# A change to a kernel

A Trainium2 kernel in raw Bass. Each change is traced through the code before it is run; then its result is given, and at the end why.

## The inputs

From the reference program:

~~~python
D_MODEL = 2048
BATCH = 1
SEQ = 256
DEPTH = 1
GRID_W = 64
CTX_LEN = 256
MIX_W = D_MODEL
GDN_W = MIX_W // 2
HYENA_W = MIX_W - GDN_W
GDN_HEADS = 8
GDN_HEAD_DIM = GDN_W // GDN_HEADS
GDN_CONV = 5
GDN_CHUNK = 64
HYENA_CONV = 3
HYENA_EMB = 33
HYENA_FILTER_W = 64
HYENA_DECAY_TARGET = 1e-2
HYENA_FAST_PCT = 0.3
HYENA_SLOW_PCT = 1.5
D_FF = ((8 * D_MODEL // 3 + 255) // 256) * 256
EPS = 1e-6
COL_K = 0
COL_V = COL_K + GDN_W
COL_Q = COL_V + GDN_W
COL_BETA = COL_Q + GDN_W
COL_Z = COL_BETA + 4 * GDN_HEADS
COL_HY = COL_Z + GDN_W
IN_COLS = COL_HY + 3 * HYENA_W
kernel_name = "hybrid_gdn_hyena_prefix_dit_block"
~~~

The reference program's inputs, by name, type and shape:

~~~text
x: float32 [1, 256, 2048]
c: float32 [1, 2048]
ctx: float32 [1, 256, 2048]
c_ctx: float32 [2048]
w_mod: float32 [1, 2048, 12288]
b_mod: float32 [1, 12288]
norm_pre_mix: float32 [1, 2048]
norm_post_mix: float32 [1, 2048]
norm_pre_ffn: float32 [1, 2048]
norm_post_ffn: float32 [1, 2048]
w_in: float32 [1, 2048, 7200]
conv_qkv: float32 [1, 5, 3072]
a_log: float32 [1, 2, 8]
dt_bias: float32 [1, 2, 8]
gdn_norm: float32 [1, 128]
conv_hy: float32 [1, 3, 3072]
conv_hy_b: float32 [1, 3072]
filt_w1: float32 [1, 33, 64]
filt_b1: float32 [1, 64]
filt_freq1: float32 [1, 64]
filt_w2: float32 [1, 64, 64]
filt_b2: float32 [1, 64]
filt_freq2: float32 [1, 64]
filt_w3: float32 [1, 64, 64]
filt_b3: float32 [1, 64]
filt_freq3: float32 [1, 64]
filt_w4: float32 [1, 64, 2048]
hyena_bias: float32 [1, 1024]
w_out: float32 [1, 2048, 2048]
w_gate: float32 [1, 2048, 5632]
w_up: float32 [1, 2048, 5632]
w_down: float32 [1, 5632, 2048]
~~~

## The kernel

This version passes the check below. Parts that the changes do not touch are left out, as marked.

~~~python
from contextlib import ExitStack
import numpy as np
import concourse.bass as bass
from concourse import mybir
F32 = mybir.dt.float32
F32R = mybir.dt.float32r
BF16 = mybir.dt.bfloat16
I32 = mybir.dt.int32
ALU = mybir.AluOpType
ACT = mybir.ActivationFunctionType
P = 128
D = 2048
KT_N = D // P
SEQ = 256
TOK = 512
CH = 128
NCHUNK = TOK // CH
HEADS = 8
# ... lines 19 to 30 left out
ORDER = ((2, 3, 0, 1), (3, 2, 1, 0))
# ... lines 32 to 40 left out
class Stream:
# ... lines 42 to 51 left out
    def tile(self, p, i, j):
        return p.base + p.n * i + j
    def gap(self, slots, t):
        return next((t - u for u in range(t - 1, -1, -1) if slots[u] == slots[t]), None)
    def free(self, slots, p, i, j):
# ... lines 57 to 60 left out
        return None if g is None else self.tile(p, i, j) - g + 1
# ... lines 62 to 69 left out
    def refill(self, p, i, j):
        if isinstance(i, int):
            t = self.tile(p, i, j)
            return [self.at(u) for u in range(t + 1, min(t + 4, self.total)) if self.release[u] == t]
        found = None
        for n in range(p.iters if p.joined else p.iters - 1):
            t = self.tile(p, n, j)
            ahead = [u - t for u in range(t + 1, min(t + 4, self.total)) if self.release[u] == t]
            if found is None:
                found = ahead
            if found != ahead:
                raise ValueError(f"{p.name}: tile {j} is followed by {found} and {ahead}")
        return [(p, i + (j + a) // p.n, (j + a) % p.n) for a in found]
    def landed(self, p, i, j):
        s = p.raw[j]
        before = sum(1 for t in range(p.base) if self.raw[t] == s)
# ... lines 86 to 103 left out
    C, S = np.cos(t * w), np.sin(t * w)
# ... lines 105 to 118 left out
def build(nc, A, out):
    ctx = ExitStack()
    with ctx:
# ... lines 122 to 140 left out
        modc = at("mod", 128, [P, 2, 96])
        bmod = at("bmod", 128.75, [P, 96])
        taps = at("taps", 129.125, [P, HEADS, 15])
        hytaps = at("hytaps", 129.625, [P, HEADS, 9])
        hybias = at("hy_biases", 129.90625, [P, HEADS, 3])
        small = at("small", 130, [P, 64])
        cvec = at("c_vec", 130.5, [P, 3, 2 * KT_N])
        hv = [at(f"head_vectors{u}", kb, [P, 7 * NCHUNK * 2]) for u, kb in enumerate((131, 205.0625))]
# ... lines 149 to 167 left out
        qT = at("q_T", G0_, [P, 2, P])
# ... lines 169 to 171 left out
        ktok, vtok, kT, qe = ([at(f"{n}{u}", G0_ + 14 + 8 * u + 2 * q, [P, NCHUNK, P]) for u in range(2)]
                              for q, n in enumerate(("k_tok", "v_tok", "k_T", "qe")))
        bZ = [at(f"Z{d}", G0_ + 30 + 2 * d, [P, NCHUNK, P]) for d in range(2)]
# ... lines 175 to 183 left out
        xc = at("xc", 156, [P, KT_N, TOK])
        xsq = [at(f"x_sq{u}", kb, [P, 4, TOK]) for u, kb in enumerate((188, 148))]
        rr = at("rms", 192, [P, 3, TOK])
        rows = at("mod_rows", 198, [P, TOK])
        cpad = at("c_padded", 201.0625, [P, KT_N, 32])
        sel = at("row_select", 203.0625, [P, 2])
        gw = at("w_gates", 120, [P, KT_N, 2, 16])
        gw_raw = at("w_gates_raw", 96, [P, KT_N, 4, 32])
# ... lines 192 to 198 stand in the diff
        mtile_o = [at(f"w_mod_tile_o{s}", 188 + 8 * s, [P, TILE]) for s in range(2)]
        macc_d = at("w_mod_sum_d", 22, [P, 512])
        mpiece_d = [at(f"w_mod_piece_d{s}", 24 + 2 * s, [P, 512]) for s in range(4)]
        gb = at("gate_rows", 158.0625, [P, 2, TOK])
        filt = at("filt", 8, [P, 2, 2 * HY_CH])
# ... lines 204 to 212 left out
        kri = at("k_re_im", 32, [P, KT_N, TOK])[:, :, SEQ:]
# ... lines 214 to 232 left out
        uh = at("ff_up", 122, [P, 2, SEQ])
# ... lines 234 to 240 left out
        G = [ctx.enter_context(nc.psum_tensor(f"g{i}", [P, 512], F32)) for i in range(6)]
        O = [ctx.enter_context(nc.psum_tensor(f"o{i}", [P, 512], F32)) for i in range(2)]
        H0, Hf = Phase("head0", 3, 1, [2, 1, 0], [0, 3, 0]), Phase("heads_first", 6, 1, [1, 0] * 3, [1, 0] * 3)
        H = Phase("heads", 12, 3, [1, 0] * 6, [1, 0] * 6, joined=True)
        HT = Phase("heads_tail", 11, 1, [1, 0] * 5 + [1], [1, 0] * 5 + [1])
# ... lines 246 to 249 left out
        DN = Phase("down", 44, 1, split=[1, 0] * 22, loads=[2 if q in (2, 5, 8) else 1 for q in range(DN_TILES)] * 4)
        st = Stream([H0, Hf, H, HT, W0, W, Fa0, Fa, Fb, DN])
        st.plan()
        N_CONST, N_HEAD_CONST = 2, 6
# ... lines 254 to 261 left out
        DNK = 11
        kri_d = nc.dram_tensor("k_re_im_spilled", (P, KT_N, SEQ), F32, kind="Internal").ap()
        landed = [sem(f"raw_landed{s}") for s in range(RAW_SLOTS)]
        hi_ready, lo_ready, w_used = sem("w_hi_ready"), sem("w_lo_ready"), sem("w_tile_used")
        head_consts_in = sem("head_consts_in")
        c_in, consts_in, res_in, stored = sem("c_in"), sem("consts_in"), sem("res_in"), sem("stored")
        x_in = [sem(f"x_in{j}") for j in range(4)]
        cs_ready, cs_act, xsq_done, xsum_done, xn_done = sem("c_ready"), sem("c_act"), sem("x_squared"), sem("x_summed"), sem("x_normed")
# ... lines 270 to 272 left out
        mod_used, rows_out, rows_t, mod_cols = sem("mod_tile_used"), sem("mod_rows_out"), sem("mod_rows_t"), sem("mod_cols")
# ... lines 274 to 278 left out
        gates_act, gates_dve, gates_t = sem("gates_act"), sem("gates_dve"), sem("gates_pe")
        gw_in, gw_packed, gparts, gparts_out, gsum = sem("gate_weights_in"), sem("gate_weights_packed"), sem("gate_parts"), sem("gate_parts_out"), sem("gates_summed")
        evac, taps_done, tanh_st, silu_done = sem("head_tile_out"), sem("conv_taps_done"), sem("conv_tanh"), sem("silu_done")
# ... lines 282 to 333 left out
        def tile_number(p, i, j):
            return st.tile(p, i, j)
# ... lines 336 to 354 left out
        BETA, HALF_BETA, EG, NEG_BETA_EG, E_REM, E_LAST, BETA_GAP = range(7)
        X, Y, Z, F, OO = G[0], G[1], G[2], (G[3], G[4]), G[5]
# ... lines 357 to 377 left out
        def split_hi(e, p, i, j):
            e.wait_ge(landed[p.raw[j]], st.landed(p, i, j))
            e.copy(whi[p.split[j]][:], raw[p.raw[j]][:]).then_inc(hi_ready, 1)
        def split_lo(e, p, i, j):
            e.wait_ge(hi_ready, st.tile(p, i, j) + 1)
            e.tensor_tensor(wlo[p.split[j]][:], raw[p.raw[j]][:], whi[p.split[j]][:].bitcast(F32),
                            ALU.subtract).then_inc(lo_ready, 1)
        def refill(e, split, p, i, j):
            e.wait_ge(w_used, st.tile(p, i, j) + 1)
            for u in st.refill(p, i, j):
                split(e, *u)
# ... lines 389 to 534 left out
        def uh_pe(pe, h, taps):
            pe.wait_ge(taps_done, taps)
# ... lines 537 to 541 left out
        def head_piece(pe, p, i, j, kind, k0, k1):
# ... lines 543 to 553 left out
            if k1 == KT_N:
                last.then_inc(w_used, 1)
# ... lines 556 to 608 left out
        def first_out_piece(pe, j, q):
# ... lines 610 to 620 left out
            if q == 3:
                last.then_inc(w_used, 1)
        def gates_pe(pe, slot):
            if slot == 1:
                pe.wait_ge(gates_dve, 2)
                for c in range(NCHUNK):
                    last = pe.transpose(G[0][:, c * 64:c * 64 + 48], gb[0:48, 0, c * P:(c + 1) * P], IDN[0:48, 0:48])
                last.then_inc(gates_t, 1)
            elif slot == 3:
                pe.wait_ge(gates_dve, 3)
                for d in range(2):
                    pe.matmul(G[1][:, d * 32:(d + 1) * 32], TRI[d], gt[:, :, 8 * d:8 * d + 8], start=True, stop=True)
                pe.matmul(G[2][:, 0:64], ONES, gt[:, :, :], start=True, stop=True).then_inc(gates_t, 1)
        def head_pe(pe, p, i, j0, g, u):
            def pr(n):
                t, q = (n // 8, n % 8) if n < 16 else (2 + (n - 16) // 4, (n - 16) % 4)
                w = 2 if n < 16 else 4
                head_piece(pe, p, i, j0 + t, HEAD_TILES[t], w * q, w * q + w)
            def inv(step):
                inverse_pe(pe, g, u, step)
            def scan(step):
                if not (isinstance(g, int) and g == 0):
                    scan_pe_(pe, g - 1, 1 - u, step)
            def uh():
                if not (isinstance(g, int) and g == 0):
                    uh_pe(pe, g - 1, taps_count(g - 1, 5))
            def mod():
                mod_column_sum(pe, 16 * g + 16, [macc_h], F[1])
            def late_row():
# ... lines 650 to 664 stand in the diff
                if n < 44:
                    head_piece(pe, HT, 0, n // 4, TAIL_TILES[n // 4], 4 * (n % 4), 4 * (n % 4) + 4)
                else:
                    first_out_piece(pe, n // 4 - 11, n % 4)
            def inv(step):
                inverse_pe(pe, g, u, step)
            def scan(step):
                scan_pe_(pe, g - 1, 1 - u, step)
            def scan2(step):
                scan_pe_(pe, g, u, step)
            def uh():
                uh_pe(pe, g - 1, taps_count(g - 1, 5))
# ... lines 677 to 682 left out
            uh(); pr(0); scan("z0"); pr(1); scan("s0"); inv("tok"); scan("k1"); pr(2); scan("z1"); inv("dec"); scan("s1")
            pr(3); scan("k2"); inv("dT"); pr(4); scan("z2"); pr(5); scan("s2"); pr(6); scan("k3"); inv("kT"); inv("qT"); pr(7)
            inv("kk"); scan("o2"); scan("z3"); pr(8); pr(9); inv("u"); scan("o3"); pr(10); inv("Y1"); pr(11); pr(12)
            inv("UT1"); pr(13); inv("DN2"); inv("Y2"); scan("tr"); pr(14); inv("UT2"); pr(15); inv("DN3"); inv("Y3")
            pr(16); inv("UT3"); pr(17); inv("DN4"); inv("Y4"); pr(18); inv("UT4"); pr(19); inv("DN5"); inv("Y5"); pr(20)
            inv("UT5"); pr(21); inv("DN6"); inv("Y6"); uh2(); pr(22); inv("UT6"); pr(23); hu(0); scan2("z0"); pr(24); scan2("s0"); hu(1)
            scan2("k1"); hu(2); scan2("z1"); pr(25); scan2("s1"); pr(26); hb(0); pr(27); scan2("k2"); pr(28); hu(3); pr(29)
# ... lines 690 to 693 left out
        def _(pe):
            def chunk(m, *between):
                for j in range(4):
                    t = 4 * m + j
                    s = MOD_SLOT[t]
                    pe.wait_ge(mod_landed[s], 16 * MOD_SLOT[:t + 1].count(s))
                    if j == 0 and m >= 2:
                        pe.wait_ge(rows_out, m - 1)
                    if t == 28:
                        pe.wait_ge(fl_act, 11)
                    for kk in range(4):
                        last = pe.matmul(mod_bank(m)[32 * kk:32 * kk + 32, :], cpad[:, 4 * j + kk],
                                         mraw[s][:, kk * 512:(kk + 1) * 512], start=(j == 0), stop=(j == 3))
                    last.then_inc(mod_used, 1)
                    if j == 0 and m:
                        rows_to_columns(m - 1)
                    if j < len(between):
                        between[j]()
# ... lines 712 to 718 left out
            def gates_part(i):
                if i == 0:
                    pe.wait_ge(gw_packed, 1)
                pe.wait_ge(h_hi, 4 * i + 4)
                for g in range(4):
                    last = pe.matmul(G[2][32 * g:32 * g + 32, :], gw[:, 4 * i + g].rearrange("p a r -> p (a r)"), xc[:, 4 * i + g], start=(i == 0), stop=(i == 3))
                last.then_inc(gparts, 1)
            def gates_sum():
                pe.wait_ge(gparts_out, 1)
                pe.matmul(G[2][0:64, :], gsel[:].rearrange("p a q r -> p (a q r)"), rr[:, 2], start=True, stop=True).then_inc(gsum, 1)
# ... lines 729 to 733 left out
            def squares_sum():
                pe.wait_ge(xsum_rows, 1)
                pe.matmul(G[2][:, :], ONES, rr[:, 2], start=True, stop=True).then_inc(xsum_done, 1)
# ... lines 737 to 749 left out
            def spin(n):
                for _ in range(n):
                    pe.matmul(G[5][:, :], ONES, sqt[:, 0:4 * P], start=True, stop=True)
# ... lines 753 to 757 left out
            def spectra(n0, n1):
                for n in range(n0, n1):
                    spectrum(n)
            def k_part(k0, k1):
                head_piece(pe, H0, 0, 0, "k", k0, k1)
            def v_part(k0, k1):
                head_piece(pe, H0, 0, 1, "v", k0, k1)
            def q_part(k0, k1):
                head_piece(pe, H0, 0, 2, "q", k0, k1)
            pe.wait_ge(c_in, 32)
            rates()
            mlp(0)
            mlp(1)
            pe.wait_ge(cs_ready, 1)
            chunk(0, lambda: (squares(0), squares(1), mlp(2)), lambda: (squares(2), spin(2), taps_(0, 3)),
                  lambda: (squares(3), squares_sum(), taps_(3, 8)))
# ... lines 774 to 794 stand in the diff
            first_chunk(3)
            q_part(12, KT_N)
            head_pe(pe, Hf, 0, 0, 0, 0)
            for i in range(H.iters):
                head_pe(pe, H, i, 0, 2 * i + 1, 1)
                head_pe(pe, H, i, 6, 2 * i + 2, 0)
            tail_pe(pe)
            def out_tile(j):
                pe.wait_ge(wo_free, j + 3)
                mm_term(pe, O[j % 2][:, :SEQ], W, 0, j, lambda k: mh[:, k], lambda k: ml[:, k], 0, 3 * KT_N).then_inc(w_used, 1)
# ... lines 805 to 831 left out
            def ff_tiles(p, i, m0, j0=0):
                for j in range(j0, 4):
                    b = (O[0], O[1], G[2], G[3])[j]
                    pe.wait_ge(hi_ready, st.tile(p, i, j) + 1)
# ... lines 836 to 838 left out
                    pe.wait_ge(lo_ready, st.tile(p, i, j) + 1)
                    for k in range(KT_N):
                        last = mm_lower(pe, b, p.split[j], k, h2h[:, k], k == KT_N - 1)
                    last.then_inc(w_used, 1)
            tile_ready(pe, Fa0, 0, 1)
            pe.wait_ge(ff_act, 1)
            for k in range(KT_N):
                pe.wait_ge(h2_lo, k + 1)
                for j in range(2):
                    last = mm_pair(pe, O[j], Fa0.split[j], k, h2[:, k], h2h[:, k], k == 0, k == KT_N - 1)
                    if k == KT_N - 1:
                        last.then_inc(w_used, 1)
# ... lines 851 to 855 left out
            for i in range(DN.iters):
                for j in range(DN.n):
# ... lines 858 to 872 left out
                    last.then_inc(w_used, 1)
# ... lines 874 to 883 left out
        def inverse_act(act, h, u, step):
# ... lines 885 to 891 left out
            elif step == "be":
                w_iv(act, h - 1, "A")
                for c in range(NCHUNK):
                    last = act.activation(bBeta[:, c], TRI[1], ACT.Identity, scale=hvv[u][:, BETA_GAP, c, 0:1],
                                          bias=hvv[u][:, BETA, c, 1:2])
# ... lines 897 to 934 left out
        def scan_act_(act, h, u, step):
# ... lines 936 to 942 left out
            for d in BOTH:
                w_sp(act, d, h, f"z{n}")
                if n < 3:
                    act.activation(vs[d][:], F[d][:, at_chunk(0)], ACT.Copy,
                                   scale=hvv[u][:, E_REM, ORDER[d][n], d:d + 1]).then_inc(scan_act[d], 1)
                if n >= 2:
                    act.copy(vt[d][:, 1], F[d][:, at_chunk(0)]).then_inc(scan_act[d], 1)
        def uh_act(act, h):
            act.wait_ge(uh_t, h + 1)
            act.copy(utok[:, :, bass.ds(h * P, P)], OO[:, 2 * P:4 * P].rearrange("p (t n) -> p t n", t=2)).then_inc(uh_out, 1)
# ... lines 953 to 955 left out
        def filter_evac(act, q):
            part, f, n = q // 4, (q // 2) % 2, q % 2
            act.wait_ge(fl_pe, 12 + q)
            act.copy(kri_f[part][:, f, 2 * n:2 * n + 2], G[3 + q % 3][:, :].rearrange("p (c n) -> p c n", c=2)).then_inc(fl_act, 1)
        @block.scalar
        def _(act):
# ... lines 962 to 967 left out
            act.activation(cvec[:, 1], cvec[:, 0], ACT.Tanh, scale=0.5).then_inc(cs_act, 1)
# ... lines 969 to 975 left out
            def rows_evac(m):
                act.wait_ge(mod_used, 4 * m + 4)
                if m:
                    act.wait_ge(rows_t, m)
                act.copy(rows[:], mod_bank(m)[:, :]).then_inc(rows_out, 1)
            def h_part(i):
                act.wait_ge(scal_ready, i + 1)
                for k in range(4 * i, 4 * i + 4):
                    act.activation(xc[:, k, 0:SEQ], xc[:, k, 0:SEQ], ACT.Identity, bias=modc[:, 0, k:k + 1],
                                   scale=scal[:, 0, 0, k:k + 1])
                act.drain()
                for k in range(4 * i, 4 * i + 4):
                    act.wait_ge(hx_ready, k + 1)
                    act.copy(hh[:, k], xc[:, k]).then_inc(h_hi, 1)
# ... lines 990 to 1002 left out
            act.activation(rr[:, 2], G[0][:, :], ACT.Copy, scale=1.0 / 32).then_inc(xsum_rows, 1)
# ... lines 1004 to 1013 left out
            filter_evac(act, 5)
            act.wait_ge(mod_used, 16)
            act.wait_ge(gw_in, 16)
            act.copy(gw[:], gw_raw[:, :, 0:2, 0:16]).then_inc(gw_packed, 1)
            split_hi(act, H0, 0, 0)
            filter_evac(act, 6)
# ... lines 1020 to 1046 stand in the diff
                    act.wait_ge(taps_done, taps_count(h - 1, t - 1))
                else:
                    wait_count(act, taps_done, taps_count(h - 2, 5))
                w_ip(act, h - 1, "tok")
                o, s = O[p.split[j] % 2], 1 if t == 2 else 2
                view = o[:, :s * SEQ].rearrange("p (s n) -> p s n", s=s)
                act.copy(pre[:, 0:s, 2:2 + SEQ], view)
                act.activation(silu[t][:], view, ACT.Copy, scale=middle).then_inc(evac, 1)
            def evac_z(p, i, j, h):
                tile_done(act, p, i, j)
                wait_count(act, zs_done, h)
                act.copy(zbuf[:], O[p.split[j]][:, :SEQ]).then_inc(evac, 1)
            def z_tanh_(p, i, j, h):
                act.wait_ge(evac, tile_number(p, i, j) + 1)
                w_ov(act, h - 1, "mix")
                act.activation(zs[:], zbuf[:], ACT.Tanh, scale=0.5).then_inc(z_tanh, 1)
            def evac_hy(p, i, j, taps_before, dst, middle, bias):
# ... lines 1064 to 1066 left out
                act.copy(pre[:, 0, 2:2 + SEQ], o)
                act.activation(dst, o, ACT.Identity, scale=middle, bias=bias).then_inc(evac, 1)
            def conv_tanh(h, t):
                act.wait_ge(taps_done, taps_count(h - 1, t))
                wait_count(act, silu_done, 3 * h + t)
                n = silu[t].shape[1]
                act.activation(th[:, 0:n], silu[t][:], ACT.Tanh, scale=0.5).then_inc(tanh_st, 1)
            def gates_act2():
                act.wait_ge(gates_dve, 4)
                act.activation(tabs[:, 4:6], tabs[:, 4:6], ACT.Exp)
# ... lines 1077 to 1093 stand in the diff
            def head_act(p, i, j0, g, u):
                def re(t):
                    refill(act, split_hi, p, i, j0 + t)
                def rp():
                    if not (isinstance(g, int) and g == 0):
                        act.wait_ge(w_used, st.tile(p, i, j0))
                        split_hi(act, p, i, j0 + 1)
                def mc():
                    act.drain()
                    act.copy(mct[:].unsqueeze(1), taps[:, bass.ds(g + 1, 1), 2:15:5])
                    act.copy(hmct[:, 0:3].unsqueeze(1), hytaps[:, bass.ds(g, 1), 1:9:3])
                    act.copy(hmct[:, 3:6].unsqueeze(1), hybias[:, bass.ds(g, 1), :])
                    act.drain()
                def ev(t):
                    if t < 3:
                        evac_qkv(p, i, j0 + t, g + 1, t, mct[:, t:t + 1])
# ... lines 1110 to 1123 left out
                def inv(step):
                    inverse_act(act, g, u, step)
                def scan(step):
                    if not (isinstance(g, int) and g == 0):
                        scan_act_(act, g - 1, 1 - u, step)
# ... lines 1129 to 1132 left out
            def tail_act():
# ... lines 1134 to 1155 left out
                def inv(step):
                    inverse_act(act, g, u, step)
                def scan(step):
                    scan_act_(act, g - 1, 1 - u, step)
                def scan2(step):
                    scan_act_(act, g, u, step)
                def mh_(h0, h1):
                    w_ov(act, h1 - 1, "mix")
                    tile_done(act, HT, 0, HT.n - 1)
                    act.copy(mh[:, h0:h1], mixf[:, h0:h1]).then_inc(mix_hi, 1)
                def yh(c):
                    tile_done(act, HT, 0, HT.n - 1)
                    act.wait_ge(hy_y, c + 1)
                    act.copy(mh[:, 8 + 2 * c:10 + 2 * c], x0[:, 2 * c:2 * c + 2]).then_inc(y_hi, 1)
                act.wait_ge(w_used, st.tile(HT, 0, 0))
# ... lines 1171 to 1193 left out
            def root_guess(summed, sums):
                act.wait_ge(summed, KT_N)
                act.activation(r2[:, 0], sums[:, :SEQ], ACT.Ln, bias=small[:, 9:10], scale=1.0 / D).then_inc(r_ln, 1)
                act.drain()
                act.activation(r2[:, 0], r2[:, 0], ACT.Exp, scale=-0.5).then_inc(r_exp, 1)
# ... lines 1199 to 1211 left out
            def res_squares(k0, k1):
                act.wait_ge(post1, k1)
                if k1 > 8:
                    act.wait_ge(s2_sum, k1 - 8)
                act.activation(xsq2[:, k0 % 8:(k1 - 1) % 8 + 1], xres[:, k0:k1], ACT.Square).then_inc(s2_sq, 1)
# ... lines 1217 to 1275 left out
        mulv, addv, subv = ALU.mult, ALU.add, ALU.subtract
# ... lines 1277 to 1452 left out
        def _(v):
# ... lines 1454 to 1469 left out
            def mod_columns(m):
                c0 = 4 * (m // 2) + 16 * (m % 2)
                v.wait_ge(rows_t, m + 1)
                v.tensor_reduce(modc[:, :, c0:c0 + 4], G[1][:, :].rearrange("p (b g r) -> p r b g", b=4, g=4)[:, 0:2],
                                mybir.AxisListType.X, addv).then_inc(mod_cols, 1)
# ... lines 1475 to 1477 left out
            def h_scales(i):
# ... lines 1479 to 1484 left out
                for k in range(4 * i, 4 * i + 4):
                    v.tensor_scalar(xc[:, k, SEQ:TOK], xc[:, k, SEQ:TOK], scal[:, 1, 0, k:k + 1], modc[:, 1, k:k + 1],
                                    mulv, addv).then_inc(hx_ready, 1)
# ... lines 1488 to 1499 left out
            v.tensor_scalar(rr[:, 1], G[2][:, :], 1.0 / D, EPS, mulv, addv)
            v.drain()
            newton(v, rr[:, 0], rr[:, 1], rr[:, 2])
            mod_columns(1)
            def x_normed(k0, k1):
                for k in range(k0, k1):
                    last = v.tensor_tensor(xc[:, k], xc[:, k], rr[:, 0], mulv)
# ... lines 1507 to 1510 left out
            mod_columns(2)
            h_rest(0)
            x_normed(8, KT_N).then_inc(xn_done, 1)
            mod_columns(3)
            h_scales(1)
# ... lines 1516 to 1524 stand in the diff
            h_scales(3)
            h_rest(3)
            v.drain()
# ... lines 1528 to 1538 stand in the diff
            def conv_qkv(p, i, j, t, taps_):
                v.wait_ge(evac, tile_number(p, i, j) + 1)
                n = silu[t].shape[1]
                conv(v, silu[t][:], pre[:, 0:n], lambda q: taps_[:, 5 * t + q:5 * t + q + 1], KW).then_inc(taps_done, 1)
            def conv_hy(p, i, j, dst, tap, first=None):
                v.wait_ge(evac, tile_number(p, i, j) + 1)
                last = conv(v, dst, pre[:, 0, 1:3 + SEQ], tap, HW_)
                if first is not None:
# ... lines 1547 to 1549 left out
            def conv_silu(h, t):
                v.wait_ge(tanh_st, 3 * h + (t + 1))
                n = silu[t].shape[1]
                v.scalar_tensor_tensor(out=silu[t][:], in0=th[:, 0:n], scalar=1.0, in1=silu[t][:],
                                       op0=addv, op1=mulv).then_inc(silu_done, 1)
            def z_silu(h):
                v.wait_ge(z_tanh, h + 1)
                v.scalar_tensor_tensor(out=zs[:], in0=zs[:], scalar=1.0, in1=zbuf[:], op0=addv, op1=mulv).then_inc(zs_done, 1)
            def gates_dve2(slot):
                if slot == 1:
                    v.wait_ge(gates_t, 1)
                    g0 = G[0][:, 0:256].rearrange("p (c n) -> p c n", c=NCHUNK)
                    v.tensor_copy(gt[:], g0[:, :, 32:48]).then_inc(gates_dve, 1)
                    v.tensor_copy(tabs[:, BETA], g0[:, :, 0:16])
                elif slot == 3:
                    v.tensor_copy(gtr[:, 0], gt[:])
                    v.drain()
                    v.tensor_tensor(gtr[:, 1], gt[:], gtr[:, 0].bitcast(F32), subv)
                    v.wait_ge(gates_t, 2)
                    v.tensor_copy(tabs[:, EG].rearrange("p c (d h) -> p d c h", d=2),
                                  G[1][:, 0:64].rearrange("p (d c h) -> p d c h", d=2, c=NCHUNK))
                    v.drain()
                    gl = G[2][:, 0:64].rearrange("p (c n) -> p c n", c=NCHUNK)
                    v.tensor_tensor(tabs[:, E_REM], gl, tabs[:, EG], subv)
                    v.tensor_copy(tabs[:, E_LAST], gl).then_inc(gates_dve, 1)
                elif slot == 5:
                    v.wait_ge(gates_act, 2)
                    v.scalar_tensor_tensor(out=tabs[:, NEG_BETA_EG], in0=tabs[:, NEG_BETA_EG], scalar=-1.0, in1=tabs[:, BETA],
                                           op0=mulv, op1=mulv)
                    v.tensor_scalar(tabs[:, HALF_BETA], tabs[:, BETA], 0.5, None, mulv)
# ... lines 1580 to 1598 stand in the diff
                    refill(v, split_lo, p, i, j0 + t)
                def rp():
                    if not (isinstance(g, int) and g == 0):
                        v.wait_ge(w_used, st.tile(p, i, j0))
                        split_lo(v, p, i, j0 + 1)
                def cc():
                    v.drain()
                    v.tensor_copy(ct[:].unsqueeze(1), taps[:, bass.ds(g + 1, 1), :])
                    v.tensor_copy(hct[:, 0:9].unsqueeze(1), hytaps[:, bass.ds(g, 1), :])
                    v.drain()
                def cv(t):
                    if t < 3:
                        conv_qkv(p, i, j0 + t, t, ct)
                    elif t == 4:
                        conv_hy(p, i, j0 + t, cx1[:], lambda q: hct[:, q:q + 1])
                    else:
                        conv_hy(p, i, j0 + t, cvh[:], lambda q: hct[:, 3 + q:4 + q], cx1[:])
                def sm(t):
                    conv_silu(g + 1, t)
                def zm():
                    z_silu(g)
                def at_():
                    attention_dve(v, g)
                def inv(step):
                    inverse_dve(v, g, u, step)
                def scan(step):
                    if not (isinstance(g, int) and g == 0):
                        scan_dve_(v, g - 1, 1 - u, step)
                def pc(k0, k1):
                    head_pieces(v, 0 if p is Hf else i + 1 - u, u, k0, k1)
                def mod():
                    modulation(v, g + 5, 1, g + 1, F[1])
# ... lines 1631 to 1644 stand in the diff
                def re(t):
                    refill(v, split_lo, HT, 0, t)
                def cv(t):
                    if t == 1:
                        conv_hy(HT, 0, t, cx1[:], lambda q: hytaps[:, g, q:q + 1])
                    elif t == 2:
                        conv_hy(HT, 0, t, cvh[:], lambda q: hytaps[:, g, 3 + q:4 + q], cx1[:])
                    else:
                        conv_hy(HT, 0, t, x0[:, t - 3], lambda q: hytaps[:, t - 3, 6 + q:7 + q])
                def zm():
                    z_silu(g)
                def at_():
                    attention_dve(v, g)
                def inv(step):
                    inverse_dve(v, g, u, step)
                def scan(step):
                    scan_dve_(v, g - 1, 1 - u, step)
# ... lines 1662 to 1675 left out
                def hy(c):
                    v.drain()
                    v.wait_ge(hy_b, c + 1)
                    v.tensor_tensor(x0[:, 2 * c:2 * c + 2], chunks_of(Z, 2), x0[:, 2 * c:2 * c + 2], mulv).then_inc(hy_y, 1)
# ... lines 1680 to 1686 left out
                v.wait_ge(w_used, st.tile(HT, 0, 0))
# ... lines 1688 to 1711 left out
            def split_half(s):
                p, i, j = third_ff
                v.wait_ge(hi_ready, st.tile(p, i, j) + 1)
# ... lines 1715 to 1737 left out
            for k in range(KT_N):
                v.scalar_tensor_tensor(out=xres[:, k], in0=ot[:, k], scalar=scal2[:, 0, k:k + 1], in1=xres[:, k],
                                       op0=mulv, op1=addv).then_inc(post1, 1)
# ... lines 1741 to 1743 left out
            def h2_rms(k0, k1):
                v.wait_ge(h2_s, k0 // 4 + 1)
                v.tensor_tensor(h2f[:, k0:k1], h2f[:, k0:k1], mid(r2[:, 0], k1 - k0), mulv).then_inc(h2_f, k1 - k0)
            def h2_rest(k0, k1):
                for k in range(k0, k1):
                    v.wait_ge(h2_hi, k + 1)
                    v.scalar_tensor_tensor(out=h2l[:, k], in0=h2f[:, k], scalar=modc[:, 0, 48 + k:49 + k],
                                           in1=h2h[:, k].bitcast(F32), op0=addv, op1=subv).then_inc(h2_lo, 1)
# ... lines 1752 to 1762 left out
            def ff_dve(p, i, m0, lo, l0):
                for u in range(2):
# ... lines 1765 to 1767 left out
                    v.tensor_tensor(gs[:, u], gate[:, :SEQ], gs[:, u], addv).then_inc(ff_gate, 1)
# ... lines 1769 to 1810 left out
            for m, b in enumerate(TURN_BANKS):
                v.wait_ge(dn_t, m + 1)
                for k in (2 * m, 2 * m + 1):
                    v.scalar_tensor_tensor(out=res[:, k], in0=b[:, (k % 2) * SEQ:(k % 2 + 1) * SEQ], scalar=scal2[:, 2, k:k + 1],
                                           in1=xres[:, k], op0=mulv, op1=addv).then_inc(fin, 1)
        @block.gpsimd
        def _(g):
# ... lines 1818 to 1829 left out
            g.dma_start(bmod[:], A["b_mod_t"]).then_inc(consts_in, 16)
            g.wait_ge(fl_dve, 11)
            g.memset(filt[0:1, 0, HY_CH:], 0.0).then_inc(filt_zero, 1)
            g.wait_ge(mod_used, 16)
            g.dma_start(small[32:48, 0:1], A["a_log_t"]).then_inc(head_consts_in, 16)
            g.dma_start(small[32:48, 1:2], A["dt_bias_t"]).then_inc(head_consts_in, 16)
            g.dma_start(taps[:], A["conv_qkv_t"]).then_inc(head_consts_in, 16)
            g.dma_start(hytaps[:], A["conv_hy_t"]).then_inc(head_consts_in, 16)
            g.dma_start(hybias[:], A["conv_hy_b_t"]).then_inc(head_consts_in, 16)
            g.dma_start(small[:, 2:3], A["gdn_norm_t"]).then_inc(head_consts_in, 16)
            g.wait_ge(mod_used, 32)
            for j in range(4):
                if j < 3:
                    g.wait_ge(h_lo, (8, 12, KT_N)[j])
                    g.wait_ge(gparts, (2, 3, 4)[j])
# ... lines 1845 to 1849 left out
            g.wait_ge(w_used, st.tile(H0, 0, 1) + 1)
# ... lines 1851 to 1868 left out
        def _(sp):
            def load(p, i, j):
                n = st.free(st.raw, p, i, j)
                if n is not None:
                    sp.wait_ge(lo_ready, n)
                if p is DN:
# ... lines 1875 to 1878 left out
                    while k0 < 4 * q + 4:
                        k1 = min(4 * q + 4, k0 // DNK * DNK + DNK)
# ... lines 1881 to 1887 left out
                sp.dma_start(raw[p.raw[j]][:], a[step * i + first[j]]).then_inc(landed[p.raw[j]], 16)
            def stream(p):
                if p.iters <= 2:
                    for i in range(p.iters):
                        for j in range(p.n):
                            if p is HT and j == 4:
                                sp.wait_ge(macc_used, HEADS - 1)
                                sp.dma_start(dft[:], A["c_dft"]).then_inc(dft_in, 16)
                                tile_done(sp, H, 2, 7)
                                sp.wait_ge(kri_out, 32)
                                sp.dma_start(kri, kri_d).then_inc(kri_in, 16)
                            if p is W and j == 2:
                                sp.wait_ge(hy_b, 4)
                            if p is Fa0 and j == 2:
                                tile_done(sp, HT, 0, HT.n - 1)
                                sp.wait_ge(hy_p, 8)
                                sp.dma_start(xres[:], A["xres_t"]).then_inc(res_in, 16)
                            load(p, i, j)
                else:
                    with sp.Fori(0, p.iters) as i:
                        for j in range(p.n):
                            load(p, i, j)
            def mod_load(t):
                s = MOD_SLOT[t]
                before = [u for u in range(t) if MOD_SLOT[u] == s]
                if before:
                    sp.wait_ge(mod_used, before[-1] + 1)
# ... lines 1915 to 1921 stand in the diff
                    sp.wait_ge(lo_ready, 2)
                sp.dma_start(mraw[s][:], A["w_mod_t"][4 * (t // 8) + 16 * (t // 4 % 2) + t % 4]).then_inc(mod_landed[s], 16)
            sp.dma_start(cvec[:, 0], A["c_t"]).then_inc(c_in, 16)
            sp.dma_start(sqt[:], A["c_sq"]).then_inc(c_in, 16)
            sp.wait_ge(c_in, 32)
            sp.wait_ge(filt_in, 16 * 3)
            def x_load(j):
                sp.dma_start(xc[:, 4 * j:4 * j + 4], A["xc_t"][:, 4 * j:4 * j + 4]).then_inc(x_in[j], 16)
            x_load(0)
            x_load(1)
            for t in range(32):
                mod_load(t)
                if t < 2:
                    x_load(t + 2)
                if t == 15:
                    sp.wait_ge(mod_used, 10)
                    sp.dma_start(gw_raw[:].rearrange("p k a r -> p (k a r)"), A["w_gates_t"][0]).then_inc(gw_in, 16)
# ... lines 1939 to 1948 stand in the diff
                sp.dma_start(kri_d[:, 8 * part:8 * part + 8], kri_f[part][:].rearrange("p f c n -> p (f c) n")).then_inc(kri_out, 16)
            for p in (Hf, H, HT, W0):
                stream(p)
            stream(W)
            j = W.n - 1
            sp.wait_ge(landed[W.raw[j]], st.landed(W, 0, j))
            for p in (Fa0, Fa, Fb, DN):
                stream(p)
            for m in range(KT_N):
                sp.wait_ge(fin, m + 1)
                sp.dma_start(out[m], res[:, m]).then_inc(stored, 16)
            sp.wait_ge(stored, 16 * KT_N)
# ... lines 1961 to 2020 left out
~~~

## The check

Each version is built for the chip and then run in the instruction-level simulator with its race detector on. The run must end, and the outputs must be finite and agree with the reference within bounds. A version can fail by a data race, a semaphore race, a deadlock, NaN or inf, wrong values, a read of memory that it has not written, or a refusal by the build. The simulator fills memory that was never written with NaN and refuses most reads of bytes that still belong to an earlier tile.

## Change 1, to the kernel above

~~~diff
--- before.py
+++ after.py
@@ -192,7 +192,7 @@
         gsel = at("gate_select", 200, [P, 2, 2, 16])
         mraw = [at(f"w_mod_raw{s}", kb, [P, TILE]) for s, kb in enumerate((88, 104, 96, 112, 64, 72, 140, 188, 24, 148))]
         mraw_h = [at(f"w_mod_raw_h{j}", kb, [P, TILE]) for j, kb in enumerate((164, 172, 180, 148))]
-        MOD_SLOT = [0, 1, 2, 3, 4, 5, 6, 0, 1, 2, 3, 4, 5, 9, 6, 0, 4, 5, 6, 4, 5, 7, 8, 6, 4, 8, 6, 4, 8, 5, 4, 6]
+        MOD_SLOT = [0, 1, 2, 3, 4, 5, 6, 0, 1, 2, 3, 4, 5, 9, 6, 0, 4, 5, 6, 4, 3, 2, 8, 6, 4, 3, 2, 8, 6, 5, 3, 2]
         macc_h = at("w_mod_sum_h", 80, [P, 512])
         mpiece_h = [at(f"w_mod_piece_h{s}", 82 + 2 * s, [P, 512]) for s in range(3)]
         macc_o = at("w_mod_sum_o", 148, [P, 4, 512])
@@ -650,15 +650,22 @@
                 if p is Hf:
                     pe.wait_ge(rows_out, 9)
                     for b in range(4):
-                        last = pe.matmul(F[1][:, b * 2:(b + 1) * 2], rows[:, b * P:(b + 1) * P], sel[:], start=True, stop=True)
+                        last = pe.matmul(F[0][:, b * 2:(b + 1) * 2], rows[:, b * P:(b + 1) * P], sel[:], start=True, stop=True)
                     last.then_inc(rows_t, 1)
-            pr(0); pr(1); pr(2); pr(3); late_row(); scan("z0"); inv("tok"); scan("s0"); uh(); pr(4); scan("k1"); pr(5); inv("dec")
-            scan("z1"); pr(6); scan("s1"); inv("dT"); pr(7); pr(8); scan("k2"); inv("kT"); inv("qT"); pr(9); inv("kk")
+            if p is Hf:
+                pr(0); pr(1); gates_pe(pe, 1); pr(2); pr(3); gates_pe(pe, 3); pr(4); pr(5); inv("tok"); pr(6); inv("dec"); pr(7)
+            else:
+                pr(0); pr(1); pr(2); pr(3); scan("z0"); inv("tok"); scan("s0"); uh(); pr(4); scan("k1"); pr(5); inv("dec")
+                scan("z1"); pr(6); scan("s1")
+            inv("dT")
+            if p is not Hf:
+                pr(7)
+            pr(8); scan("k2"); inv("kT"); inv("qT"); pr(9); inv("kk")
             scan("z2"); pr(10); scan("s2"); pr(11); scan("o2"); inv("u"); pr(12); scan("k3"); pr(13); inv("Y1"); pr(14)
             inv("UT1"); scan("z3"); pr(15); scan("o3"); inv("DN2"); inv("Y2"); pr(16); inv("UT2"); pr(17); pr(18); pr(19)
             inv("DN3"); inv("Y3"); pr(20); pr(21); inv("UT3"); pr(22); pr(23); inv("DN4"); inv("Y4"); pr(24); pr(25)
             inv("UT4"); pr(26); pr(27); inv("DN5"); inv("Y5"); pr(28); inv("UT5"); pr(29); pr(30); inv("DN6"); inv("Y6")
-            pr(31); scan("tr"); mod(); inv("UT6")
+            pr(31); scan("tr"); late_row(); mod(); inv("UT6")
         def tail_pe(pe):
             g, u = HEADS - 1, 1
             def pr(n):
@@ -774,21 +781,19 @@
             chunk(1)
             chunk(2, lambda: spectra(0, 2), lambda: spectra(2, 3), lambda: spectra(3, 5), lambda: spectra(5, 7))
             chunk(3, lambda: spectra(7, 8), lambda: spectra(8, 10), lambda: spectra(10, 11), lambda: spectra(11, 13))
-            chunk(4, lambda: spectra(13, 15), lambda: spectra(15, 16), lambda: gates_part(0))
-            chunk(5, lambda: k_part(0, 2), lambda: k_part(2, 4), lambda: gates_part(1))
-            chunk(6, lambda: k_part(4, 6), lambda: k_part(6, 8), lambda: v_part(0, 2), lambda: gates_part(2))
-            chunk(7, lambda: k_part(8, 10), lambda: k_part(10, 12), lambda: v_part(2, 4))
+            chunk(4, lambda: spectra(13, 15), lambda: spectra(15, 16), lambda: gates_part(0), lambda: k_part(0, 2))
+            chunk(5, lambda: k_part(2, 4), lambda: k_part(4, 6), lambda: gates_part(1), lambda: k_part(6, 8))
+            chunk(6, lambda: v_part(0, 2), lambda: v_part(2, 4), lambda: spin(1), lambda: v_part(4, 6))
+            chunk(7, lambda: v_part(6, 8), lambda: gates_part(2), lambda: k_part(8, 10))
             rows_to_columns(7)
-            v_part(4, 12)
+            v_part(8, 12)
+            k_part(10, KT_N)
             gates_part(3)
-            k_part(12, KT_N)
+            v_part(12, KT_N)
             gates_sum()
-            v_part(12, KT_N)
             first_chunk(0)
-            gates_pe(pe, 1)
             q_part(0, 4)
             first_chunk(1)
-            gates_pe(pe, 3)
             q_part(4, 8)
             first_chunk(2)
             q_part(8, 12)
@@ -1020,27 +1025,25 @@
             filter_evac(act, 7)
             h_part(1)
             rows_evac(4)
+            act.wait_ge(xn_done, 1)
+            split_hi(act, H0, 0, 1)
             rows_evac(5)
-            act.wait_ge(mod_used, 22)
-            split_hi(act, H0, 0, 1)
             h_part(2)
             rows_evac(6)
             rows_evac(7)
             h_part(3)
-            act.wait_ge(gparts, 4)
-            act.copy(rr[:, 2], G[2][:, :]).then_inc(gparts_out, 1)
-            act.wait_ge(gsum, 1)
-            act.wait_ge(gates_dve, 1)
-            act.wait_ge(head_consts_in, 16 * N_HEAD_CONST)
-            act.activation(gb[0:16, 0], G[2][0:16, :TOK], ACT.Tanh, scale=0.5)
-            act.activation(gb[32:48, 0], G[2][32:48, :TOK], ACT.Identity, bias=small[32:48, 1:2])
-            act.activation(small[32:48, 4:5], small[32:48, 0:1], ACT.Exp)
-            act.drain()
-            act.activation(gb[32:48, 1], gb[32:48, 0], ACT.Abs)
-            act.drain()
-            act.activation(gb[32:48, 1], gb[32:48, 1], ACT.Exp, scale=-1.0)
-            act.drain()
-            act.activation(gb[32:48, 1], gb[32:48, 1], ACT.Ln, bias=1.0).then_inc(gates_act, 1)
+            def gates_functions():
+                act.wait_ge(gsum, 1)
+                act.wait_ge(gates_dve, 1)
+                act.activation(gb[0:16, 0], G[2][0:16, :TOK], ACT.Tanh, scale=0.5)
+                act.activation(gb[32:48, 0], G[2][32:48, :TOK], ACT.Identity, bias=small[32:48, 1:2])
+                act.activation(small[32:48, 4:5], small[32:48, 0:1], ACT.Exp)
+                act.drain()
+                act.activation(gb[32:48, 1], gb[32:48, 0], ACT.Abs)
+                act.drain()
+                act.activation(gb[32:48, 1], gb[32:48, 1], ACT.Exp, scale=-1.0)
+                act.drain()
+                act.activation(gb[32:48, 1], gb[32:48, 1], ACT.Ln, bias=1.0).then_inc(gates_act, 1)
             def evac_qkv(p, i, j, h, t, middle):
                 tile_done(act, p, i, j)
                 if t:
@@ -1077,17 +1080,20 @@
                 act.activation(tabs[:, 3], tabs[:, 2], ACT.Exp)
                 act.activation(tabs[:, 2], tabs[:, 2], ACT.Exp).then_inc(gates_act, 1)
             def first_act():
-                act.wait_ge(w_used, st.tile(H0, 0, 0) + 1)
+                act.wait_ge(head_consts_in, 16 * N_HEAD_CONST)
+                evac_qkv(H0, 0, 0, 0, 0, taps[:, 0, 2:3])
                 split_hi(act, H0, 0, 2)
-                for t in range(3):
-                    if t == 1:
-                        split_hi(act, Hf, 0, 0)
-                    elif t == 2:
-                        refill(act, split_hi, H0, 0, t)
-                    evac_qkv(H0, 0, t, 0, t, taps[:, 0, 5 * t + 2:5 * t + 3])
-                    conv_tanh(0, t)
-                    if t == 0:
-                        gates_act2()
+                act.wait_ge(gparts, 4)
+                act.copy(rr[:, 2], G[2][:, :]).then_inc(gparts_out, 1)
+                conv_tanh(0, 0)
+                evac_qkv(H0, 0, 1, 0, 1, taps[:, 0, 7:8])
+                split_hi(act, Hf, 0, 0)
+                gates_functions()
+                conv_tanh(0, 1)
+                evac_qkv(H0, 0, 2, 0, 2, taps[:, 0, 12:13])
+                refill(act, split_hi, H0, 0, 2)
+                gates_act2()
+                conv_tanh(0, 2)
                 act.wait_ge(rows_t, 8)
                 act.wait_ge(first_used, 4)
                 act.copy(rows[:], G[5][:, :]).then_inc(rows_out, 1)
@@ -1516,9 +1522,9 @@
             split_lo(v, H0, 0, 0)
             h_rest(1)
             mod_columns(4)
+            split_lo(v, H0, 0, 1)
             mod_columns(5)
             h_scales(2)
-            split_lo(v, H0, 0, 1)
             h_rest(2)
             mod_columns(6)
             mod_columns(7)
@@ -1528,11 +1534,12 @@
             v.memset(gb[0:48], 0.0).then_inc(gates_dve, 1)
             v.wait_ge(head_consts_in, 16 * N_HEAD_CONST)
             v.tensor_scalar(small[:, 3:4], small[:, 2:3], 0.5, None, mulv)
-            v.wait_ge(gates_act, 1)
-            v.tensor_scalar(gb[0:16, 0], gb[0:16, 0], 0.5, 0.5, mulv, addv)
-            v.scalar_tensor_tensor(out=gb[32:48, 1], in0=gb[32:48, 0], scalar=0.0, in1=gb[32:48, 1], op0=ALU.max, op1=addv)
-            v.drain()
-            v.tensor_scalar(gb[32:48, 0], gb[32:48, 1], small[32:48, 4:5], -1.0, mulv, mulv).then_inc(gates_dve, 1)
+            def gate_rows():
+                v.wait_ge(gates_act, 1)
+                v.tensor_scalar(gb[0:16, 0], gb[0:16, 0], 0.5, 0.5, mulv, addv)
+                v.scalar_tensor_tensor(out=gb[32:48, 1], in0=gb[32:48, 0], scalar=0.0, in1=gb[32:48, 1], op0=ALU.max, op1=addv)
+                v.drain()
+                v.tensor_scalar(gb[32:48, 0], gb[32:48, 1], small[32:48, 4:5], -1.0, mulv, mulv).then_inc(gates_dve, 1)
             v.memset(pre[:, :, 0:2], 0.0)
             v.memset(pre[:, :, 2 + SEQ:4 + SEQ], 0.0)
             v.drain()
@@ -1580,19 +1587,19 @@
                     v.tensor_tensor(tabs[:, BETA_GAP, :, 0:HEADS], tabs[:, BETA, :, 0:HEADS], tabs[:, BETA, :, HEADS:], subv)
                     v.memset(tabs[:, BETA_GAP, :, HEADS:], 0.0)
             def first_dve():
+                conv_qkv(H0, 0, 0, 0, taps[:, 0])
                 split_lo(v, H0, 0, 2)
+                conv_silu(0, 0)
+                conv_qkv(H0, 0, 1, 1, taps[:, 0])
+                split_lo(v, Hf, 0, 0)
+                gate_rows()
+                conv_silu(0, 1)
                 gates_dve2(1)
-                for t in range(3):
-                    if t == 1:
-                        split_lo(v, Hf, 0, 0)
-                    elif t == 2:
-                        refill(v, split_lo, H0, 0, t)
-                    conv_qkv(H0, 0, t, t, taps[:, 0])
-                    if t == 0:
-                        gates_dve2(3)
-                    conv_silu(0, t)
-                    if t == 0:
-                        gates_dve2(5)
+                conv_qkv(H0, 0, 2, 2, taps[:, 0])
+                gates_dve2(3)
+                refill(v, split_lo, H0, 0, 2)
+                conv_silu(0, 2)
+                gates_dve2(5)
                 v.wait_ge(lev_in, 16)
             def head_dve(p, i, j0, g, u):
                 def re(t):
@@ -1631,14 +1638,14 @@
                 def late_row():
                     if p is Hf:
                         v.wait_ge(rows_t, 9)
-                        v.tensor_tensor(modc[:, 0, 48:52], F[1][:, 0:8:2], bmod[:, 48:52], addv)
-                inv("hv"); pc(0, 1); scan("v0"); pc(1, 3); late_row(); rp(); scan("S0"); pc(3, 4); scan("v1"); pc(4, 5); scan("w1"); pc(5, 6)
+                        v.tensor_tensor(modc[:, 0, 48:52], F[0][:, 0:8:2], bmod[:, 48:52], addv)
+                inv("hv"); pc(0, 1); scan("v0"); pc(1, 3); rp(); scan("S0"); pc(3, 4); scan("v1"); pc(4, 5); scan("w1"); pc(5, 6)
                 inv("nr"); scan("S1"); pc(6, 7); inv("kt"); inv("bb"); scan("v2"); pc(7, 9); scan("w2"); cc(); pc(9, 10); inv("A")
                 scan("v3"); inv("U0"); pc(10, 11); inv("D1"); inv("ag"); scan("S2"); inv("M1"); pc(11, 12); inv("DT1"); scan("w3")
                 cv(0); inv("M2"); inv("DT2"); re(0); inv("D2"); scan("nb"); inv("M3"); inv("DT3"); re(1); at_(); inv("D3")
                 inv("M4"); cv(1); inv("DT4"); re(2); cv(2); inv("D4"); sm(0); pc(12, 13); inv("M5"); inv("DT5"); re(3); pc(13, 14)
                 inv("D5"); sm(1); inv("M6"); pc(14, 15); inv("DT6"); pc(15, 16); cv(4); re(4); inv("D6"); sm(2); scan("mix")
-                cv(5); mod(); zm(); inv("Z")
+                cv(5); late_row(); mod(); zm(); inv("Z")
                 v.drain()
             def tail_dve():
                 g, u = HEADS - 1, 1
@@ -1915,7 +1922,7 @@
                 if t == 13:
                     sp.wait_ge(xsq_used, 4)
                 elif t == 21:
-                    sp.wait_ge(xn_done, 1)
+                    sp.wait_ge(gw_packed, 1)
                 elif t == 22:
                     sp.wait_ge(fl_act, 11)
                 elif t == 29:
@@ -1939,10 +1946,10 @@
                 elif t == 17:
                     sp.wait_ge(fl_dve, 11)
                     load(H0, 0, 0)
-                elif t == 23:
-                    sp.wait_ge(mod_used, 21)
+                elif t == 21:
+                    sp.wait_ge(mod_used, 18)
                     load(H0, 0, 1)
-            sp.wait_ge(mod_used, 31)
+            sp.wait_ge(mod_used, 25)
             load(H0, 0, 2)
             sp.wait_ge(fl_act, 11)
             for part in range(2):
~~~

### Trace

**Step 1, the diff in order.**
- `MOD_SLOT`: tiles 20, 21, 25 to 28, 30 and 31 change slot; slot 7 (188 KiB) is dropped, slots 2 (96) and 3 (112) come back.
- `head_pe`: `late_row` moves to the end and to `F[0]` (G[3]); gates_pe(1) and (3) enter `Hf`; the first line splits by phase.
- PE chunks 4 to 7: `k_part`, `v_part` and `gates_part` move earlier or later, `spin(1)` is added, and both gates_pe calls leave.
- Activation: split_hi(H0,0,1) moves before rows_evac(5) with `wait_ge(xn_done, 1)`; gate functions become `gates_functions`, and `first_act` is reordered.
- Vector: split_lo(H0,0,1) moves earlier, `gate_rows` is deferred, and `first_dve` and `late_row` are reordered.
- SP: t == 21 waits `gw_packed`, load(H0,0,1) sits at t == 21 after mod_used 18, and load(H0,0,2) follows mod_used 25.

**Step 2, slot 2 against gw_raw.** `gw_raw` at 96 has 16*4*32*4 = 8192 bytes, exactly slot 2. Its DMA waits mod_used 10, so tile 9 has been read. Tile 21 now writes slot 2. `sp.wait_ge(gw_packed, 1)` follows Activation's only read of gw_raw, `act.copy(gw[:], gw_raw...)`. The overwrite is ordered. Slot 3 spans 112 to 120 and `gw` starts at 120, so they are disjoint.

**Step 3, slot reuse by hand.** Tile 20 waits mod_used 11 (tile 10), 25 waits 21, 30 waits 26. Tile 26 waits 22 and 31 waits 27 (slot 2). Tile 27 waits 23, tile 28 waits 24, tile 29 waits 18 plus lo_ready 2. Each landed count comes from `MOD_SLOT[:t + 1].count(s)` over the same list. The new occupants of 96 and 112 could meet split buffers whose addresses are left out. The unchanged last tiles of slots 0 and 1 (15 and 8) suggest those hold the third split, but no printed line proves it.

**Step 4, raw loads.** Old load(H0,0,1) waited mod_used 21, just past tile 20 in slot 5. Now tile 17 is the last slot-5 tile before 29, and the wait is 18. Old load(H0,0,2) waited 31, past tile 30 in slot 4; now tile 24 is the last in slot 4 and the wait is 25. `Hf`'s first tile uses raw[1], a first use that `free` does not guard, and it follows that same wait. Both constants track the new list. `xn_done` replaces the mod_used 22 wait, matching slot 7's removal and rr[:,0] being read until x is normed.

**Step 5, can the early split deadlock?** The load needs mod_used 18, in chunk 4. mod_load(21) needs gw_packed, which Activation posts after mod_used 16 and gw_in. split_hi(H0,0,1) comes after rows_evac(4), while chunk 6 at j = 0 waits rows_out 5, already posted. Vector does split_lo after mod_columns(4), which needs rows_t 5 from chunk 5. v_part(0,2) in chunk 6 then has its tile. No cycle.

**Step 6, PE pieces.** k: 0-2, 2-4, 4-6, 6-8, 8-10, 10-16. v: 0-2, 2-4, 4-6, 6-8, 8-12, 12-16. All 16 are covered once. k ends before v, so w_used still goes 1, then 2. gates_part(2) waits h_hi 12 in chunk 7; h_part(2) needs rows_t 6, posted in chunk 6. k_part(8,10) needs h_rest(2), which waits on nothing later.

**Step 7, banks.** k accumulates in O[0] and v in O[1], by `O[p.split[j] % 2]`. k_part(0,2) now runs after tile 19, before rows_evac(4) can have read mod_bank(4). If mod_bank(4) were O[0], this would overwrite it. The definition of mod_bank is left out, so this stays open. v_part(0,2) follows rows_to_columns(5), which consumes the evacuated row. `spin(1)` writes G[5]; the last filter read there, filter_evac(5), precedes rows_out 5, which chunk 6 waited for. Its source `sqt` comes from c_sq; where that lies is left out.

**Step 8, gate chain.** Increments of gates_dve: memset 1, gate_rows 2, slot 1 gives 3, slot 3 gives 4; the waits are 1, 2, 3, 4. Activation takes evac k, split tile 2, waits gparts 4, copies rr[:,2]; PE does gates_sum after v. Then gates_functions posts gates_act 1, and gate_rows follows. PE meets gates_pe(1) after pr(1), whose tile was split by both engines before gates_functions and gate_rows. conv_q and slot 3 come next, and gates_pe(3) sits after pr(3) of the same tile. Vector's `refill` comes after slot 3, but PE needs only tile 0 until pr(7). gates_act2 meets gates_dve 4 and then slot 5 runs. No cycle.

**Step 9, overwrite of gate results.** gates_pe(1) writes G[0] and gates_pe(3) writes G[1] and G[2]. gates_functions reads G[2] before gates_act 1, which gate_rows precedes gates_pe with. inv("tok") may write X, Y or Z; its waits are left out, though a wait on silu of q would follow slots 1 and 3 on Vector.

**Step 10, memory no longer behind gates_act.** The `pre` memsets used to follow gates_act 1 and now may run while gates_part(3) reads xc[12:16] and gw. The gb memset at 158 to 162 covers part of xc[1:4], read by gates_part(0), which precedes rows_t 8 on PE; that is ordered. Where `pre` and `silu` lie is left out. Evac k waits w_used 1, posted after every mod tile was read, so slots 2 and 3 are out of its way.

**Step 11, late_row.** rows_out 9 is posted in first_act. PE writes G[3][:, 0:8] at the end of Hf; Vector waits rows_t 9 after cv(5), which needs pr(31). The next writer of F[0], scan z0, uses the Z that inv("Z") makes, and that follows late_row on Vector. `scan` and `uh` do nothing at g = 0, and pr(0) to pr(31) each occur once in both branches. modc[48:52] is read only by h2. rows at 198 must survive Hf; no printed head buffer writes there.

**Step 12, weighing.** Every printed count has been recomputed consistently, and no cycle exists. The riskiest new access is tile 21 over gw_raw, closed by `sp.wait_ge(gw_packed, 1)`. Two residual doubts rest on unseen lines: the early k_part against mod_bank(4), and the early `pre` writes; either would show as a data race. The forecast is a pass, with moderate confidence.

Verdict before the run: it passes the check (chance of passing: 64 in 100).

### Result

The version failed with a data race.

~~~text
RaceCondition: Single-core race (core 0)
WRITE(w_raw1_52) without proper synchronization with prior op WRITE(w_mod_raw5_146) that updates mod_landed5 to 64, but this WRITE only waited on mod_landed5 >= 48. Both are SDMA packets (numbered per (queue, engine) ring, over the whole run, in the order their producers registered them): prior is packets on HWDGE queue of SP (qSPDynamicHW) engines 0,1,2,3,4,5,6,7,8,9,10,11,12,13,14,15 (#38 on engine 0); current is packets on HWDGE queue of SP (qSPDynamicHW) engines 0,1,2,3,4,5,6,7,8,9,10,11,12,13,14,15 (#44 on engine 0): same ring (engine 0), but no packet from #38 up to (not including) #44 c [cut]
Prior Instruction I-13915 :  SP DMACopy wait:S[w_lo_ready]>=2 out=[dt.float32@w_mod_raw5_146_set:[[2048, 128], [1, 2048]]] in=[dt.float32@in_w_mod_t_set+7602176:[[2048, 128], [1, 2048]]] queue=qSPDynamicHW mode=Copy oob_is_err=True cce_op=AluOpType.bypass single_packet=False ant_dge_precooked=True  update:S[mod_landed5]+=16
Current Instruction I-13926 :  SP DMACopy wait:S[w_lo_ready]>=2 out=[dt.float32@w_raw1_52_set:[[2048, 128], [1, 2048]]] in=[dt.float32@in_w_heads_t_set+1835008:[[2048, 128], [1, 2048]]] queue=qSPDynamicHW mode=Copy oob_is_err=True cce_op=AluOpType.bypass single_packet=False ant_dge_precooked=True  update:S[raw_landed1]+=16
~~~

## Trying a fix

The prior write is mod tile 29: the new `MOD_SLOT` gives slot 5 to tiles 5, 12, 17 and 29, so mod_landed5 reaches 64 with tile 29. The current write, to raw 1 with `w_lo_ready` >= 2, is `Hf`'s first tile; likely raw 1 shares slot 5's bytes. Before it SP has waited only `mod_used` 25, which proves slot 5 up to tile 17, hence 48. Its lo_ready wait covers the split of H0's tile 1, not tile 29. The change from 31 to 25 fits load(H0,0,2), whose slot 4 ends with tile 24, but uncovers this later load. A repair must order the `Hf` load after PE's read of tile 29, `mod_used` 30. Placed before `stream(Hf)`, it keeps the early H0 load. The message is cut after the ring comparison.

~~~diff
--- before.py
+++ after.py
@@ -1955,4 +1955,5 @@
             for part in range(2):
                 sp.dma_start(kri_d[:, 8 * part:8 * part + 8], kri_f[part][:].rearrange("p f c n -> p (f c) n")).then_inc(kri_out, 16)
+            sp.wait_ge(mod_used, 30)
             for p in (Hf, H, HT, W0):
                 stream(p)
~~~

PE waits for tile 29 to land before its matmuls raise mod_used to 30, so the new wait orders both that DMA and its read before the `Hf` write. PE reaches 30 in chunk 7 without any `Hf` tile, so no cycle arises. The remaining risk is a second fault hidden by the first, above all in the `pre` memsets, in the early split or in bank reuse, where addresses are left out. Chance of passing: 71 in 100.

The patched version failed with a data race.

~~~text
RaceCondition: Single-core race (core 0)
READ(tabs_64) without proper synchronization with prior op WRITE(tabs_64) which is DVE instruction #165, but this READ is only synchronized with DVE instructions through #162.
Prior Instruction I-10198 : DVE TensorScalarPtr wait:S[gates_act]>=2 out=[dt.float32@tabs_64_set+192:[[448, 128], [1, 64]]] in=[dt.float32@tabs_64_set+192:[[448, 128], [1, 64]], -1, dt.float32@tabs_64_set:[[448, 128], [1, 64]]] op0=AluOpType.mult reverse0=False op1=AluOpType.mult reverse1=False apply_transpose=False is_tensor_scalar_addr=False is_scalar_tensor_tensor=True is_tensor_tensor_scan=False negate_second_output=False 
Current Instruction I-10203 : DVE TensorCopy wait:S[lev_in]>=16 out=[dt.float32@head_vectors0_74_set:[[56, 128], [1, 56]]] in=[dt.float32@tabs_64_set:[[448, 128], [8, 56]]] 
~~~

### A second try, on top of the first

The run no longer reports the slot 5 race; another fault it hid now shows. DVE #165 is slot 5's `scalar_tensor_tensor`, which writes `tabs[:, NEG_BETA_EG]` after `gates_act` >= 2. The current DVE copy, waiting `lev_in` >= 16, reads `tabs` into head_vectors0; likely it is `inv("hv")`. It is ordered only after DVE #162. Before the change `gates_dve2(5)` ran at t == 0, and two further convolution and silu rounds, with waits on Activation, followed it. The change made it last in `first_dve`; `lev_in` is a DMA wait and proves nothing of these DVE writes. The later writes of `HALF_BETA` and `BETA_GAP` are exposed alike. A `v.drain()` after slot 5 must complete all of them and keeps the new order.

~~~diff
--- before.py
+++ after.py
@@ -1601,4 +1601,5 @@
                 conv_silu(0, 2)
                 gates_dve2(5)
+                v.drain()
                 v.wait_ge(lev_in, 16)
             def head_dve(p, i, j0, g, u):
~~~

The drain completes every slot 5 write before the head's first copy reads `tabs`, `HALF_BETA` and `BETA_GAP` included. It alters no semaphore count and adds no wait on another engine, so it cannot close a cycle. The other reordered Vector steps still have convolutions or semaphore waits between write and read. A later fault in the moved `late_row`, in bank G[3] or in unseen buffer addresses could still surface. Chance of passing: 77 in 100.

The patched version passed the check.

The runs confirm both orderings; the patched version was not run on a chip. The patch cures both faults and keeps the new order. "SP has waited only `mod_used` 25" is false: tiles 30 and 31 waited for 26 and 27, also too low. That the reader is `inv("hv")` was a guess. The drain could equally follow the `lev_in` wait.

## Why change 1 failed

The deciding rule is in the Trainium skill's page "DMA: Bandwidth & Descriptors": two DMAs on one queue are not ordered, and a completion semaphore is needed. The old `sp.wait_ge(mod_used, 31)` supplied that order. A chip is exposed too: chunk 7 could multiply head weights as modulation weights.

The second fault's rule is in the skill's page "VectorE: DVE Perf Modes": program order does not make a same-engine read after a write safe.

The trace in hindsight. Step 4 went wrong. It says "`Hf`'s first tile uses raw[1], a first use that `free` does not guard, and it follows that same wait", then "Both constants track the new list."

It is not a first use: `H0`'s tile 1 already has raw 1, and the message shows the guard, `w_lo_ready>=2`. The step matched 18 and 25 to the two `H0` loads alone. It named tile 29 as slot 5's next user yet never held it against the `Hf` load that the old 31 also protected. The old `mod_used` 21 before load(H0,0,1) pointed at slot 5 sharing raw 1.

Step 12 repeats the error: it says that every printed count has been recomputed consistently and that the riskiest new access is tile 21 over `gw_raw`.

Steps 2 and 3 checked the slots against other mod tiles, `gw_raw` and `gw`, and step 3 only raised the split buffers; neither checked a later raw load against tile 29.

Step 8 followed the gate counts through slot 5 and stopped at "No cycle." It did not ask what on Vector reads `tabs` next, now that `gates_dve2(5)` ends `first_dve`'s work. That counts between engines close no cycle says nothing of a read after a write inside one engine.

The two doubts of step 12, the early `k_part` and the `pre` writes, stand unchanged in the patched version, where the checker reported nothing.

To carry over. When a semaphore wait before a group of loads is lowered, list every later load that leaned on it, and compare the new count with the last tile in each buffer that aliases that load's destination. A shared queue or an equal older wait does not order the two writes. When a step is moved next to its reader on the same engine, check that a drain, or a wait that leads back, directly or through other engines, to an increment on the write or on a later compute instruction of that engine, still stands between them; the `lev_in` wait stood there and ordered none of the slot 5 writes on Vector.
